# Retimed schedule for the fused GLA, short-conv and FFN block: new weight interleave, staged gpsimd loads paced by weight casts, decay gate clamp moved to ScalarE

A Trainium2 kernel in Tile, reviewed for correctness before it was run.

## The reference

~~~python
import jax, jax.numpy as jnp
from jax import lax
import numpy as np
D_MODEL = 2048
BATCH = 1
SEQ = 256
DEPTH = 1
GLA_HEADS = 4
GLA_KEY_DIM = D_MODEL // 2
GLA_VALUE_DIM = D_MODEL
GLA_HEAD_K = GLA_KEY_DIM // GLA_HEADS
GLA_HEAD_V = GLA_VALUE_DIM // GLA_HEADS
GK_RANK = 16
GATE_LOGIT_NORMALIZER = 16.0
CHUNK = 64
CONV_WIDTH = D_MODEL
CONV_K = 3
FFN_HIDDEN = ((8 * D_MODEL + 3 * 256 - 1) // (3 * 256)) * 256
EPS = 1e-6
IN_SPLITS = [
    GLA_KEY_DIM,
    GLA_KEY_DIM,
    GLA_VALUE_DIM,
    GLA_VALUE_DIM,
    GK_RANK,
    CONV_WIDTH,
    CONV_WIDTH,
    CONV_WIDTH,
    D_MODEL,
    D_MODEL,
]
IN_COLS = int(sum(IN_SPLITS))
SPLIT_IDX = [int(i) for i in np.cumsum(IN_SPLITS)[:-1]]
kernel_name = "hybrid_gla_shortconv_gated_merge"
def rmsnorm(x, w):
    xf = x.astype(jnp.float32)
    y = xf * lax.rsqrt(jnp.mean(xf * xf, axis=-1, keepdims=True) + EPS)
    return (y * w.astype(jnp.float32)).astype(x.dtype)
def gla_chunked(q, k, v, log_g):
    b_, s, h, dk = q.shape
    dv = v.shape[-1]
    n = s // CHUNK
    f32 = jnp.float32
    def chunks(t):
        return t.astype(f32).reshape(b_, n, CHUNK, h, t.shape[-1]).transpose(1, 0, 3, 2, 4)
    qc = chunks(q) * (dk ** -0.5)
    kc = chunks(k)
    vc = chunks(v)
    gc = chunks(log_g)
    bcum = jnp.cumsum(gc, axis=3)
    b_last = bcum[..., -1:, :]
    q_dec = qc * jnp.exp(bcum)
    k_dec = kc * jnp.exp(-bcum)
    k_to_end = kc * jnp.exp(b_last - bcum)
    causal = jnp.tril(jnp.ones((CHUNK, CHUNK), dtype=bool))
    scores = jnp.einsum('nbhik,nbhjk->nbhij', q_dec, k_dec)
    scores = jnp.where(causal, scores, 0.0)
    o_intra = jnp.einsum('nbhij,nbhjv->nbhiv', scores, vc)
    def step(state, inp):
        q_d, k_e, v_n, decay = inp
        o_inter = jnp.einsum('bhik,bhkv->bhiv', q_d, state)
        state = state * decay[:, :, 0, :, None] + jnp.einsum('bhjk,bhjv->bhkv', k_e, v_n)
        return state, o_inter
    state0 = jnp.zeros((b_, h, dk, dv), f32)
    _, o_inter = lax.scan(step, state0, (q_dec, k_to_end, vc, jnp.exp(b_last)))
    o = o_intra + o_inter
    return o.transpose(1, 0, 3, 2, 4).reshape(b_, s, h, dv)
def causal_depthwise_conv(u, w):
    s = u.shape[1]
    up = jnp.pad(u, ((0, 0), (CONV_K - 1, 0), (0, 0)))
    return sum(up[:, j:j + s, :] * w[j] for j in range(CONV_K))
def hybrid_mixer(h, w_in, w_gk_up, b_gk_up, gla_norm_w, conv_w, w_out):
    b_, s, _ = h.shape
    proj = jnp.einsum('bsd,de->bse', h, w_in)
    (q, k, v, g_out, gk_low, gate_b, gate_c, xc, merge_a, merge_b) = jnp.split(proj, SPLIT_IDX, axis=-1)
    gk = jnp.einsum('bsr,rk->bsk', gk_low, w_gk_up) + b_gk_up
    log_g = jax.nn.log_sigmoid(gk.astype(jnp.float32)) / GATE_LOGIT_NORMALIZER
    o = gla_chunked(q.reshape(b_, s, GLA_HEADS, GLA_HEAD_K),
                    k.reshape(b_, s, GLA_HEADS, GLA_HEAD_K),
                    v.reshape(b_, s, GLA_HEADS, GLA_HEAD_V),
                    log_g.reshape(b_, s, GLA_HEADS, GLA_HEAD_K))
    o = rmsnorm(o, gla_norm_w).astype(h.dtype)
    y_a = (o * jax.nn.silu(g_out.reshape(b_, s, GLA_HEADS, GLA_HEAD_V))).reshape(b_, s, GLA_VALUE_DIM)
    y_b = gate_b * causal_depthwise_conv(gate_c * xc, conv_w)
    merged = jax.nn.sigmoid(merge_a) * y_a + jax.nn.sigmoid(merge_b) * y_b
    return jnp.einsum('bse,ed->bsd', merged, w_out)
def swiglu(h, w_gate_up, w_down):
    gu = jnp.einsum('bsd,df->bsf', h, w_gate_up)
    gate, up = jnp.split(gu, [FFN_HIDDEN], axis=-1)
    return jnp.einsum('bsf,fd->bsd', jax.nn.silu(gate) * up, w_down)
def setup_inputs(seed: int = 0) -> dict:
    key = jax.random.key(seed)
    ks = jax.random.split(key, 12)
    f32 = jnp.float32
    nrm = lambda k, shape, scale: jax.random.normal(k, shape, f32) * scale
    return {
        "x": nrm(ks[0], (BATCH, SEQ, D_MODEL), 1.0),
        "mix_norm_w": 1.0 + nrm(ks[1], (DEPTH, D_MODEL), 0.02),
        "w_in": nrm(ks[2], (DEPTH, D_MODEL, IN_COLS), D_MODEL ** -0.5),
        "w_gk_up": nrm(ks[3], (DEPTH, GK_RANK, GLA_KEY_DIM), GK_RANK ** -0.5),
        "b_gk_up": nrm(ks[4], (DEPTH, GLA_KEY_DIM), 0.1),
        "gla_norm_w": 1.0 + nrm(ks[5], (DEPTH, GLA_HEAD_V), 0.02),
        "conv_w": nrm(ks[6], (DEPTH, CONV_K, CONV_WIDTH), CONV_K ** -0.5),
        "w_out": nrm(ks[7], (DEPTH, D_MODEL, D_MODEL), D_MODEL ** -0.5),
        "ffn_norm_w": 1.0 + nrm(ks[8], (DEPTH, D_MODEL), 0.02),
        "w_gate_up": nrm(ks[9], (DEPTH, D_MODEL, 2 * FFN_HIDDEN), D_MODEL ** -0.5),
        "w_down": nrm(ks[10], (DEPTH, FFN_HIDDEN, D_MODEL), FFN_HIDDEN ** -0.5),
        "final_norm_w": 1.0 + nrm(ks[11], (D_MODEL,), 0.02),
    }
def reference(x, mix_norm_w, w_in, w_gk_up, b_gk_up, gla_norm_w, conv_w, w_out,
              ffn_norm_w, w_gate_up, w_down, final_norm_w):
    h = x
    for l in range(DEPTH):
        h = h + hybrid_mixer(rmsnorm(h, mix_norm_w[l]), w_in[l], w_gk_up[l], b_gk_up[l],
                             gla_norm_w[l], conv_w[l], w_out[l])
        h = h + swiglu(rmsnorm(h, ffn_norm_w[l]), w_gate_up[l], w_down[l])
    return rmsnorm(h, final_norm_w)
_drawn_inputs = setup_inputs
def setup_inputs(seed=0):
    import zlib
    import numpy as np
    out = dict(_drawn_inputs(seed))
    spreads = {}
    factors = {'b_gk_up': 4.433, 'gla_norm_w': 8.0, 'ffn_norm_w': 4.424, 'final_norm_w': 2.909}
    for name, (base, spread) in spreads.items():
        noise = np.random.default_rng([zlib.crc32(name.encode()), seed]).standard_normal(out[name].shape)
        drawn = base * np.exp(spread * noise) if base else spread * noise
        out[name] = __import__('jax').numpy.asarray(drawn.astype(out[name].dtype))
    for name, factor in factors.items():
        out[name] = (out[name] * factor).astype(out[name].dtype)
    return out
~~~

## The kernel before

This version passed the check below.

Parts that the change does not touch are left out, as marked.

~~~python
from contextlib import ExitStack
import concourse.bass as bass
import concourse.tile as tile
from concourse import mybir
from concourse._compat import with_exitstack
from concourse.masks import make_identity
F32 = mybir.dt.float32
F32R = mybir.dt.float32r
I8 = mybir.dt.int8
AF = mybir.ActivationFunctionType
ALU = mybir.AluOpType
AX = mybir.AxisListType
P = 128
T = 256
NT = T // P
D = 2048
KC = D // P
H = 4
DK = 256
DV = 512
C = 64
NCH = T // C
NM = 1024 // P
RANK = 16
FF = 5632
EPS = 1e-6
PIECE = 1024
# ... lines 28 to 37 left out
def plan():
# ... lines 39 to 49 left out
    for n in range(4):
        groups.append((f"wo{n}", "w_out", 0, KC, n * 512, 512))
    for p, (f0, f1) in enumerate(PARTS):
        for f in range(f0, f1):
            groups.append((f"fg{f}", "w_gu", 0, KC, f * 512, 512))
            groups.append((f"fu{f}", "w_gu", 0, KC, FF + f * 512, 512))
        for n, (c0, w) in enumerate(DOWN[p]):
            groups.append((f"dn{p}_{n}", "w_dn", f0 * 512, (f1 - f0) * 4, c0, w))
    return groups
PARTS = ((0, 3), (3, 6), (6, 9), (9, 11))
WHOLE = ((0, 512), (512, 512), (1024, 512), (1536, 512))
DOWN = (WHOLE, WHOLE, WHOLE, ((0, 512), (512, 512), (1024, 512), (1536, 256), (1792, 256)))
PLAIN_IN = ("v0", "v1", "g0", "ma0", "g1", "gb0", "mb0", "ma1", "gb1", "mb1", "g2", "ma2", "gb2", "mb2", "gb3", "mb3")
PAIRS_IN = (("k2", "q2"), ("v2", "v3"), ("gc0", "xc0"), ("gc1", "xc1"), ("gc2", "xc2"), ("gc3", "xc3"), ("g3", "ma3"))
PLACE = (4, 0, 4, 0, 0, 0, 0)
LEAD = 6
SEVENS = (3, 4, 5, 6, 7, 9, 10)
DEAL = {
    "k2": "00100 10010 01110 01010 00101000",
    "v2": "10100 11110 01200 00210 10000100",
    "gc0": "10011 00201 21111 22121 00210001",
    "gc1": "01110 11111 01002 00210 00010001",
    "gc2": "10110 12211 11202 11110 01000111",
    "gc3": "01111 01121 01001 11201 00111010",
    "g3": "30100 00100 00210 01201 00000000",
    "fg0": "00313 02123 00130 10100 12000110",
    "fg3": "01111 01111 01111 01111 00000000",
    "fg4": "01111 01111 01111 01110 00000000",
    "fg5": "00211 01110 01210 10300 00000100",
    "fg6": "01111 01111 02101 00021 00000000",
    "fg7": "01111 00111 01211 01111 00000000",
# ... lines 81 to 83 left out
PLAIN = (1, 2, (0, (0, 1, 2)), (1, (3, 4, 5)), 8, (2, (6, 7, 8)))
def piece_list():
    out = []
    for key, mat, r0, nk, c0, w in plan():
        n = PIECE // w
        out.append([(key, mat, r0 + k * P, k, min(n, nk - k), c0, w) for k in range(0, nk, n)])
    return [p for two in zip(out[0], out[1]) for p in two] + [p for g in out[2:] for p in g]
def seven_list(pair):
    out = [(what, q) for q in range(4) for what in ("11", "t1", "t3", "t2", "t4")]
    twos = (("21", 0), ("21", 1), ("22", 0), ("21", 2), ("22", 1), ("21", 3), ("22", 2), ("22", 3))
    return [(pair, e) for e in out + list(twos)]
def deal_of(pair):
    return pair and [int(n) for n in DEAL[pair[0]].replace(" ", "")]
def mixed(pair, eights, gaps):
    assert sum(gaps) == len(eights)
    out, put = [], 0
    for e, n in zip(seven_list(pair), gaps):
# ... lines 101 to 112 left out
def block_of(key):
    return int((key[0] if isinstance(key, tuple) else key)[2:])
def down_of(part, n, f):
    first = 4 * (f - PARTS[part][0])
    return [(f"dn{part}_{n}", k) for k in range(first, first + 4, PIECE // DOWN[part][n][1])]
# ... lines 118 to 144 left out
def block_kernel(ctx, tc, x, xt, cols_in, gkw_in, gku_in, gnw, conv_w, finw, w_in, w_out, w_gu, w_dn, out):
# ... lines 146 to 148 left out
    const = ctx.enter_context(tc.tile_pool(name="const", bufs=1))
    wraw = ctx.enter_context(tc.tile_pool(name="wraw", bufs=6))
    whi = ctx.enter_context(tc.tile_pool(name="whi", bufs=6))
    wlo = ctx.enter_context(tc.tile_pool(name="wlo", bufs=5))
    aT = ctx.enter_context(tc.tile_pool(name="aT", bufs=1))
    sT = ctx.enter_context(tc.tile_pool(name="sT", bufs=1))
    psum = ctx.enter_context(tc.tile_pool(name="psum", bufs=1, space=bass.MemoryType.PSUM))
    turn = {"b": 0, "ax": 0, "of": 6}
    def bank(shape, name, tag=None):
# ... lines 158 to 160 left out
        return psum.tile(shape, F32, tag=tag, name=name)
# ... lines 162 to 168 left out
    LOOK = 5
    stream = stream_list()
    index, rows = {}, {}
    for key, mat, _, k0, n, _, w in piece_list():
        index[(key, k0)] = (mat, rows.get(mat, 0), n, w)
        rows[mat] = rows.get(mat, 0) + 1
    ready = {}
    hooks = {}
    count = {"loaded": 0, "used": 0, "tick": 0}
    pending = []
    held = {}
    halfway = []
    def fetch(key, k0, pool=wraw, tag="raw"):
        mat, j, n, w = index[(key, k0)]
        raw = pool.tile([P, n, w], F32, tag=tag, name=tag, bufs={"x": 1, "y": 2}.get(tag))
        nc.sync.dma_start(raw, mats[mat][j].rearrange("p (k c) -> p k c", c=w))
        return raw
    def high(raw, piece, a=0, b=None):
        hi, n = piece[0], piece[2]
        ks = slice(a, b or n)
        nc.scalar.copy(hi[:, ks, :], raw[:, ks, :])
    def low(raw, piece, a=0, b=None):
        hi, lo, n = piece
        ks = slice(a, b or n)
        nc.vector.tensor_tensor(out=lo[:, ks, :], in0=raw[:, ks, :], in1=hi[:, ks, :].bitcast(F32), op=ALU.subtract)
    def sum_of(pair, what, q):
        one, two = pair
        if what == "21":
            return fetch(one, 4 * q + 2)
        if what == "22":
            return fetch(two, 4 * q + 2)
        if what == "11":
            if pair == ("gc0", "xc0") and q == 0:
                held["pool"] = CoverPool()
            held["y"] = fetch(one, 4 * q, held["pool"], "y")
            return held["y"]
        y = held["y"]
        if what == "t1":
            held["x"] = fetch(two, 4 * q, held["pool"], "x")
            raw = wraw.tile([P, 2, 512], F32, tag="raw", name="raw")
            nc.vector.tensor_tensor(out=raw, in0=y, in1=held["x"], op=ALU.add)
            return raw
        x = held["x"]
        other = y if what == "t2" else fetch(two if what == "t3" else one, 4 * q + 2)
        raw = wraw.tile([P, 2, 512], F32, tag="raw", name="raw")
        nc.vector.tensor_tensor(out=raw, in0=x, in1=other, op=ALU.add)
        held["x"] = raw
        return raw
    def load_piece():
        i = count["loaded"]
        count["loaded"] += 1
        if i < len(stream):
# ... lines 221 to 225 left out
            else:
                mat, j, n, w = index[(key, k0)]
                raw = wraw.tile([P, n, w], F32, tag="raw", name="raw")
                step = n // 2 if i < 2 else n
            piece = [whi.tile([P, n, w], F32R, tag="hi", name="hi"), None, n]
# ... lines 231 to 233 left out
            else:
                if i < 2:
                    piece[1] = wlo.tile([P, n, w], F32R, tag="lo", name="lo")
# ... lines 237 to 251 left out
    def finish_low():
        raw, piece, key, k0 = halfway.pop(0)
        piece[1] = wlo.tile([P, piece[2], PIECE // piece[2]], F32R, tag="lo", name="lo")
        low(raw, piece)
        ready[(key, k0)] = piece
    def later(delay, fn):
        pending.append((count["tick"] + delay, fn))
    def tick():
# ... lines 260 to 269 left out
    count["gap"] = 2
    def one_at_a_time(delay, fn):
        spaced.append((count["tick"] + delay, fn))
    def take(key, k0):
# ... lines 274 to 297 left out
    written = set()
    def whole(hi, lo, name):
        def part(t, k):
            assert (name, k // 4) in written
            return hi[:, k, t * P:(t + 1) * P], lo[:, k, t * P:(t + 1) * P]
        return part
    def blocks(hi, lo, name):
        def part(t, k):
            assert (name, k // 4, t) in written
            return hi[k // 4][:, k % 4, t * P:(t + 1) * P], lo[k // 4][:, k % 4, t * P:(t + 1) * P]
        return part
    def eights(key, a, done, tags=None):
        mine = tags or [lent.pop(0) for _ in range(NT)]
        ps = [bank([P, 512], f"{key}_{t}", tag) for t, tag in enumerate(mine)]
# ... lines 312 to 325 left out
    def sevens(name, pool, a, s, second, done, tags=None):
# ... lines 327 to 331 left out
        for _ in range(28):
            piece, (what, q) = yield
            first, last = q == 0, q == 3
            if what == "11":
                quad(pa, lambda j: a(0, 4 * q + j), piece, first, last)
                if last:
                    v2 = pool().tile([P, 512], F32, tag="v2", name="v2")
# ... lines 339 to 343 left out
            elif what == "t2":
                quad(pc, lambda j: s(1, q, j), piece, first, last)
                if last:
                    u[1] = second(1) if second else pc
                    nc.vector.tensor_tensor(out=v2, in0=pc, in1=v2, op=ALU.subtract)
                    v3 = pool().tile([P, 512], F32, tag="v3", name="v3")
# ... lines 350 to 375 left out
    def sums(tiles, name):
        hi, lo = tiles
        def part(s, q, j):
            assert (name, q) in written
            return hi[:, q, s, j, :], lo[:, q, s, j, :]
# ... lines 381 to 400 left out
    cols = const.tile([P, 40], F32, name="cols")
    mixc, bgk, ffc = cols[:, 0:16], cols[:, 16:24], cols[:, 24:40]
    omain = ctx.enter_context(tc.tile_pool(name="omain", bufs=1))
    gla = ExitStack()
    gpool = gla.enter_context(tc.tile_pool(name="gpool", bufs=1))
    warm = gpool.tile([P, 512], mybir.dt.bfloat16, tag="sch", name="warm", bufs=2)
    nc.vector.memset(warm, 0.0)
    spare = const.tile([P, 2], F32, name="spare")
# ... lines 409 to 413 left out
    gw = gpool.tile([P, KC, P], F32R, tag="bc", name="gw")
    nc.gpsimd.memset(gw.bitcast(F32)[:, :, 32:P], 0.0)
    gkr = gpool.tile([P, KC, RANK], F32, tag="kq", name="gkr")
    xh = aT.tile([P, KC, T], F32R, tag="ah", name="xh")
    xl = aT.tile([P, KC, T], F32R, tag="al", name="xl")
# ... lines 419 to 442 left out
    xs = [gpool.tile([P, NM, T], F32, tag=tag, name="xs") for tag in ("ek", "eq")]
# ... lines 444 to 459 left out
    def transpose_gain(q, hi, lo, tiles):
        raw = dpool.tile([P, 4, T], F32, tag="sg7", name="hraw")
        for m in range(2):
            ps = lend([P, 2, T], "tr")
            for j in range(2):
                for t in range(NT):
                    c = 4 * q + 2 * m + j
                    nc.tensor.transpose(out=ps[:, j, t * P:(t + 1) * P], in_=h[:, t, c * P:(c + 1) * P], identity=ident)
            for j in range(2):
                c = 4 * q + 2 * m + j
                nc.scalar.activation(raw[:, 2 * m + j, :], ps[:, j, :], AF.Copy, scale=ffc[:, c:c + 1])
        cs = slice(4 * q, 4 * q + 4)
        nc.scalar.copy(hi[:, cs, :], raw)
        nc.vector.tensor_tensor(out=lo[:, cs, :], in0=raw, in1=hi[:, cs, :].bitcast(F32), op=ALU.subtract)
        sum_blocks(raw, q, tiles, dpool.tile([P, 4, 2, P], F32, tag="sg8", name="hsum"))
        written.update((("h", q), ("hs", q)))
    def transpose_block(src, t, hi, lo, name):
        ps = lend([P, 4, P], "trb")
        for j in range(4):
            nc.tensor.transpose(out=ps[:, j, :], in_=src[:, j * P:(j + 1) * P], identity=ident)
        ts = slice(t * P, (t + 1) * P)
        nc.scalar.copy(hi[:, :, ts], ps)
        nc.vector.tensor_tensor(out=lo[:, :, ts], in0=ps, in1=hi[:, :, ts].bitcast(F32), op=ALU.subtract)
        written.add((*name, t))
    gk_ps = aux([P, T], "gk_ps")
    def gk_chunks(k0):
        for k in range(k0, k0 + 4):
            nc.tensor.matmul(gk_ps, lhsT=gw[:, k, :], rhs=xl[:, k, :], start=k == 0, stop=False)
            nc.tensor.matmul(gk_ps, lhsT=gw[:, k, :], rhs=xh[:, k, :], start=False, stop=k == KC - 1)
    ident = const.tile([P, P], F32, name="ident")
    ones = const.tile([P, P], F32, name="ones")
    eps = const.tile([P, 1], F32, name="eps")
    mask = gpool.tile([P, NT, P], I8, name="mask")
    restart = gpool.tile([P, T], F32, name="restart")
    ssx4 = const.tile([P, NT, 4], F32, name="ssx4")
    ssx = const.tile([P, NT], F32, name="ssx")
    r1 = const.tile([P, NT], F32, name="r1")
    r1sq = const.tile([P, NT], F32, name="r1sq")
    r1q = const.tile([P, NT], F32, name="r1q")
    rb = gpool.tile([P, T], F32, name="rb")
    gnb = gpool.tile([P, DV], F32, name="gnb")
    gku = gpool.tile([P, NT * DV], F32, tag="vl", name="gku")[0:96, :]
    gus = gpool.tile([P, NT * DV], F32R, tag="vh", name="gus")[0:96, :]
    gkl = gpool.tile([P, 3 * P], F32, tag="scr", name="gkl")[0:32, 0:T]
    gks = gpool.tile([P, 3 * P], F32R, tag="scl", name="gks", bufs=2)[0:96, 0:T]
    xq = {}
    def load_x(j):
        xq[j] = gpool.tile([P, NT, 512], F32, tag=("exk", "exq")[j % 2], name="xq")
        nc.sync.dma_start(xq[j], xv[:, :, j * 512:(j + 1) * 512])
    def load_rest():
        nc.sync.dma_start(gku, gku_in)
        nc.sync.dma_start(gnb, gnw.to_broadcast([P, DV]))
    def make_constants():
        make_identity(nc, ident)
        nc.gpsimd.memset(ones, 1.0)
        nc.gpsimd.memset(eps, EPS)
        maskf = gpool.tile([P, P], F32, tag="sch", name="maskf", bufs=2)
        nc.gpsimd.affine_select(out=maskf, in_=ones, pattern=[[1, P]], compare_op=ALU.is_ge,
                                fill=0.0, base=0, channel_multiplier=-1)
        for t in range(NT):
            nc.vector.tensor_copy(mask[:, t, :], maskf)
        nc.gpsimd.memset(restart, 1.0)
        nc.gpsimd.memset(restart.rearrange("p (n c) -> p n c", c=C)[:, :, 0:1], 0.0)
    def x_squares(j):
        for t in range(NT):
            square_sum(xq[j][:, t, :], ssx4[:, t, j:j + 1], xq[j][:, t, :])
    def x_rstd():
        nc.vector.tensor_reduce(out=ssx, in_=ssx4, axis=AX.X, op=ALU.add)
        rstd_of(ssx, D, r1)
        nc.vector.tensor_tensor(out=r1sq, in0=r1, in1=r1, op=ALU.mult)
        nc.vector.tensor_scalar(out=r1q, in0=r1, scalar1=DK ** -0.5, scalar2=None, op0=ALU.mult)
    def spread_rstd():
        rb_ps = aux([P, T], "rb_ps")
        for t in range(NT):
            spread = gpool.tile([P, P], F32, tag="sch", name="spread", bufs=2)
            nc.vector.tensor_scalar(out=spread, in0=ones, scalar1=r1[:, t:t + 1], scalar2=None, op0=ALU.mult)
            nc.tensor.matmul(rb_ps[:, t * P:(t + 1) * P], lhsT=spread, rhs=ident, start=True, stop=True)
        nc.vector.tensor_copy(rb, rb_ps)
    def split_up():
        nc.scalar.copy(gus, gku)
        nc.vector.tensor_tensor(out=gus[64:96, :], in0=gku[64:96, :], in1=gus[64:96, :].bitcast(F32),
                                op=ALU.subtract)
    later(3, make_constants)
    for j in range(4):
        later(H_AT[j], lambda j=j: load_x(j))
        later(SQ_AT[j], lambda j=j: x_squares(j))
    later(6, load_rest)
    later(9, split_up)
    later(11, x_rstd)
    later(12, spread_rstd)
    rows = {}
    def keep_rows(key, t, ps, pool, tag):
        if t == 0:
            rows[key] = pool.tile([P, NT, 512], F32, tag=tag, name="rows")
        nc.scalar.activation(rows[key][:, t, :], ps, AF.Copy, scale=(r1 if key[0] == "k" else r1q)[:, t:t + 1])
    def decayed(what, half, t, src):
        ps = lend([P, 4, P], "turned")
        for m in range(4):
            nc.tensor.transpose(out=ps[:, m, :], in_=src[:, m * P:(m + 1) * P], identity=ident)
        ms, ts = slice(4 * half, 4 * half + 4), slice(t * P, (t + 1) * P)
        by = [(eq if what == "q" else ek)[:, ms, ts]]
        if t == (what == "q"):
            by.append(across[what][:, ms])
        for e in by:
            nc.vector.tensor_tensor(out=e, in0=e, in1=ps, op=ALU.mult)
    def split_low():
        nc.vector.tensor_tensor(out=gkl, in0=gk_ps[0:32, :], in1=rb[0:32, :], op=ALU.mult)
        nc.scalar.copy(gks[0:32, :], gkl)
        nc.vector.tensor_tensor(out=gks[32:64, :], in0=gkl, in1=gks[0:32, :].bitcast(F32), op=ALU.subtract)
        nc.scalar.copy(gks[64:96, :], gkl)
    za = zm = bc = eq = ek = None
    def decay_logits(m0):
        nonlocal za, zm
        if za is None:
            za = gpool.tile([P, NM, T], F32, tag="ek", name="za")
            zm = gpool.tile([P, NM, T], F32, tag="eq", name="zm")
        zp = aux([P, 2, T], "zp")
        for j in range(2):
            nc.tensor.matmul(zp[:, j, :], lhsT=gus[:, (m0 + j) * P:(m0 + j + 1) * P], rhs=gks, start=True, stop=True)
        for j in range(2):
            m = m0 + j
            nc.scalar.activation(za[:, m, :], zp[:, j, :], AF.Abs, bias=bgk[:, m:m + 1])
            nc.vector.tensor_scalar(out=zm[:, m, :], in0=zp[:, j, :], scalar1=bgk[:, m:m + 1], scalar2=0.0,
                                    op0=ALU.add, op1=ALU.min)
    inv = 1.0 / 16.0
    def ch(n):
        return bc[:, :, n * C:(n + 1) * C]
    def last(n):
        return bc[:, :, (n + 1) * C - 1:(n + 1) * C].to_broadcast([P, NM, C])
    def log_decay():
        nc.scalar.activation(za, za, AF.Ln)
        nc.vector.tensor_tensor(out=zm, in0=zm, in1=za, op=ALU.add)
    def sum_decay(m0):
        nonlocal bc
        if bc is None:
            bc = gpool.tile([P, NM, T], F32, tag="bc", name="bc")
        for m in range(m0, m0 + 4):
            nc.vector.tensor_tensor_scan(out=bc[:, m, :], data0=restart, data1=zm[:, m, :],
                                         initial=0.0, op0=ALU.mult, op1=ALU.add)
    first_exp = []
    def halves(tile):
        v = tile.rearrange("p m (t n c) -> p m t n c", n=2, c=C)
        return v[:, :, :, 0, :], v[:, :, :, 1, :]
    def exponential(out, scale):
        for o, i in zip(halves(out), (halves(eq)[0], halves(bc)[1])):
            ins = nc.scalar.activation(o, i, AF.Exp, scale=scale)
            pin(ins)
        first_exp.append(ins.ins)
    def tables_within():
        nonlocal eq, ek
        eq = gpool.tile([P, NM, T], F32, tag="eq", name="eq")
        ek = gpool.tile([P, NM, T], F32, tag="ek", name="ek")
        for n in (0, 2):
            nc.vector.tensor_tensor(out=eq[:, :, n * C:(n + 1) * C], in0=ch(n), in1=last(n), op=ALU.subtract)
        exponential(ek, -inv)
    across = {}
    def tables_across():
        exk = across["k"] = gpool.tile([P, NM, P], F32, tag="exk", name="exk")
        exq = across["q"] = gpool.tile([P, NM, P], F32, tag="exq", name="exq")
        nc.gpsimd.tensor_tensor(out=exk[:, :, 0:C], in0=last(0), in1=ch(0), op=ALU.subtract)
        nc.gpsimd.tensor_tensor(out=exk[:, :, 0:C], in0=exk[:, :, 0:C], in1=last(1), op=ALU.add)
        nc.gpsimd.tensor_tensor(out=exk[:, :, C:P], in0=last(1), in1=ch(1), op=ALU.subtract)
        nc.gpsimd.tensor_tensor(out=exq[:, :, C:P], in0=ch(3), in1=last(2), op=ALU.add)
        with tc.issue_after(first_exp[-1]):
            nc.scalar.activation(exk, exk, AF.Exp, scale=inv)
            nc.scalar.activation(exq[:, :, 0:C], ch(2), AF.Exp, scale=inv)
            nc.scalar.activation(exq[:, :, C:P], exq[:, :, C:P], AF.Exp, scale=inv)
    def at(tick, fn):
        later(tick - count["tick"], fn)
    at(13, split_low)
    for i in range(4):
        at(14 + i // 2, lambda i=i: decay_logits(2 * i))
    at(17, lambda: nc.scalar.activation(za, za, AF.Sigmoid))
    at(19, log_decay)
    at(20, lambda: sum_decay(0))
    at(21, lambda: sum_decay(4))
    at(22, tables_within)
    at(23, lambda: exponential(eq, inv))
    at(25, tables_across)
    xsums = (sT.tile([P, 4, 4, 2, P], F32R, tag="sh", name="sh"), sT.tile([P, 4, 4, 2, P], F32R, tag="sl", name="sl"))
    def x_blocks(q):
        work = omain.tile([P, 4, 2, P], F32, tag="m0", name="m0")
        raw = xs[q // 2][:, 4 * (q % 2):4 * (q % 2) + 4, :]
        sum_blocks(raw, q, xsums, work)
        written.add(("xs", q))
    for q in range(4):
        at(X_AT[q], lambda q=q: x_blocks(q))
    class HeadsPool:
        def tile(self, shape, dtype, tag, name, bufs=None):
            if tag == "v2":
                return gpool.tile(shape, dtype, tag=tag, name=name)
            return omain.tile(shape, dtype, tag="m3" if tag == "y" else "m2", name=name)
    class CoverPool:
        def tile(self, shape, dtype, tag, name, bufs=None):
            return gpool.tile(shape, dtype, tag="eq" if tag == "y" else "ek", name=name)
    heads_pool = held["pool"] = HeadsPool()
    first = mm_first(gk_chunks)
    lent[:] = ["b5", "ax0", "ax1"]
    for n, key in enumerate(("k0", "q0")):
        for t in range(NT):
            later(ROWS_AT + n, lambda key=key, n=n, t=t: keep_rows(key, t, first[key][t], omain, f"m{n}"))
    sc = {}
    def scores(i):
        ps = lend([P, 3, P], "sc_ps")
        ms = (2 * i, 2 * i + 1)
        for t in range(NT):
            ts = slice(t * P, (t + 1) * P)
            for j, m in enumerate(ms):
                nc.tensor.matmul(ps[:, t, :], lhsT=ek[:, m, ts], rhs=eq[:, m, ts], start=j == 0, stop=j == 1)
        for j, m in enumerate(ms):
            nc.tensor.matmul(ps[:, 2, :], lhsT=across["k"][:, m, :], rhs=across["q"][:, m, :], start=j == 0, stop=j == 1)
        raw = gpool.tile([P, 3, P], F32, tag="scr", name="scr")
# ... lines 672 to 674 left out
        sh = gpool.tile([P, 3, P], F32R, tag="sch", name="sch", bufs=2)
        nc.scalar.copy(sh, raw)
        sl = gpool.tile([P, 3, P], F32R, tag="scl", name="scl", bufs=2)
# ... lines 678 to 680 left out
    sso = const.tile([P, NT, H], F32, name="sso")
    ro = const.tile([P, NT, H], F32, name="ro")
    def attend(i, t, tag=None):
        sh, sl = sc[i]
        vh, vl = split_v[i]
        if i not in o:
            o[i] = omain.tile([P, NT, DV], F32, tag=f"m{i}", name="o")
# ... lines 688 to 706 left out
    def place_values(i):
        if i % 2:
            two = gpool.tile([P, 2, NT, DV], F32R, tag="bc", name="two")
            split_v[i] = [two[:, n] for n in range(2)]
        else:
            split_v[i] = [gpool.tile([P, NT, DV], F32R, tag=tag, name=tag) for tag in ("vh", "vl")]
# ... lines 713 to 718 left out
    def attend_all(i):
        tick = count["tick"]
        tick = max(tick, SCORES_AT[i])
        for t in range(NT):
            at(tick + ATTEND_AT[t], lambda t=t: attend(i, t))
        at(tick + ATTEND_AT[2], lambda: head_norm(i))
    def pair_values(t, two, three):
        if t == 1:
# ... lines 727 to 730 left out
        if t == 0:
            for i in (2, 3):
                later(i - 1, lambda i=i: attend(i, 0))
                later(i - 1, lambda i=i: attend(i, 1, "b4"))
                later(i, lambda i=i: head_norm(i))
            later(4, open_gates)
    def pair_rows(t, one, two):
        both = gpool.tile([P, 2, 512], F32, tag="kq", name="rows")
        for n, (what, src) in enumerate((("k", one), ("q", two))):
            nc.scalar.activation(both[:, n, :], src, AF.Copy, scale=(r1 if what == "k" else r1q)[:, t:t + 1])
            later(1 + n, lambda n=n, what=what: decayed(what, 1, t, both[:, n, :]))
        if t == 0:
            for i in (2, 3):
                later(i + 1, lambda i=i: scores(i))
    for n, (what, t) in enumerate((("k", 0), ("k", 1), ("q", 0), ("q", 1))):
        at(DECAY_AT + n, lambda what=what, t=t: decayed(what, 0, t, rows[f"{what}0"][:, t, :]))
    for i in (0, 1):
        at(SCORES_AT[i], lambda i=i: scores(i))
    def begin_head(key):
        if key == ("k2", "q2"):
            return sevens(key[0], lambda: heads_pool, xa, sums(xsums, "xs"), None, pair_rows, ("b4", "b0", "b2", "b1", "b3"))
        if isinstance(key, tuple):
            return sevens(key[0], lambda: heads_pool, xa, sums(xsums, "xs"), None, pair_values, ("b1", "b3", "b4", "b2", "b0"))
        return eights(key, xa, lambda t, ps: values(int(key[1]), t, ps))
    ew = None
    oside = None
    mix = ExitStack()
    mh, ml = [None] * 4, [None] * 4
    us, ya, sb, merge_at = {}, {}, {}, {}
    taps = {}
    def load_taps(i):
        taps[i] = ew.tile([P, 3, 512], F32, tag="taps", name="taps")
        nc.gpsimd.dma_start(taps[i], conv_w[:, :, i * 512:(i + 1) * 512].to_broadcast([P, 3, 512]))
    def conv(i):
        u = us[i]
        moved = {}
        def move(d):
            v = moved[d] = ew.tile([P, NT, 512], F32, tag=f"u{d}", name=f"u{d}")
            nc.gpsimd.memset(v[0:d, 0, :], 0.0)
            nc.gpsimd.dma_start(v[d:112 + d, :, :], u[0:112, :, :])
            nc.gpsimd.dma_start(v[112 + d:128, :, :], u[112:128 - d, :, :])
            nc.gpsimd.dma_start(v[0:d, 1, :], u[128 - d:128, 0, :])
        def step(n):
            u1, u2 = moved[1], moved[2]
            dst, by, op = ((u1, 1, ALU.mult), (u2, 0, ALU.mult), (u, 2, ALU.mult), (u1, u2, ALU.add), (u, u1, ALU.add))[n]
            if isinstance(by, int):
                by = taps[i][:, by:by + 1, :].to_broadcast([P, NT, 512])
            pin(nc.vector.tensor_tensor(out=dst, in0=dst, in1=by, op=op))
            if n == 2 and i < 3:
                later(TAPS_AT, lambda: load_taps(i + 1))
        for d in (1, 2):
            later(MOVE_AT[d - 1], lambda d=d: move(d))
        for n in range(5):
            later(CONV_AT[i] + CONV_STEP[i] * n, lambda n=n: step(n))
    def merge(i, ts):
        v = sb[i][:, ts, :]
        pin(nc.vector.tensor_tensor(out=v, in0=v, in1=us[i][:, ts, :], op=ALU.mult))
        def add():
            pin(nc.vector.tensor_tensor(out=v, in0=v, in1=o[i][:, ts, :], op=ALU.add))
            mh[i] = omain.tile([P, 4, T], F32R, tag=f"m{i}", name="mh")
            ml[i] = oside.tile([P, 4, T], F32R, tag=f"m{i}", name="ml")
            for t in range(ts.start, ts.stop):
                one_at_a_time(TURN_AT[i], lambda t=t: transpose_block(sb[i][:, t, :], t, mh[i], ml[i], ("m", i)))
        later(1, add)
    def gated(dst, t, ps):
        nc.scalar.activation(ps, ps, AF.Sigmoid, scale=r1[:, t:t + 1])
        nc.vector.tensor_tensor(out=dst[:, t, :], in0=dst[:, t, :], in1=ps, op=ALU.mult)
    halves_of = {i: 1 + ((f"g{i}", f"ma{i}") in PAIRS_IN) for i in range(4)}
    def both(i):
        halves_of[i] -= 1
        if not halves_of[i]:
            at(max(count["tick"] + 1, merge_at.get(i, 0)), lambda: merge(i, slice(0, NT)))
    def gate(key):
        i = int(key[-1])
        def done(t, ps):
# ... lines 806 to 810 left out
            elif key[:-1] == "gb":
                if t == 0:
                    sb[i] = ew.tile([P, NT, 512], F32, tag="sb", name="sb")
# ... lines 814 to 821 left out
    def gate_pair(pair):
        i = int(pair[0][-1])
        def second(t):
            to, tag = {"gc": (us, "u"), "gb": (sb, "sb")}[pair[0][:-1]]
            if i not in to:
                to[i] = ew.tile([P, NT, 512], F32, tag=tag, name=tag)
# ... lines 828 to 849 left out
    def open_gates():
        nonlocal ew, oside
        gla.close()
        oside = ctx.enter_context(tc.tile_pool(name="oside", bufs=1))
        held["pool"] = ctx.enter_context(tc.tile_pool(name="xy", bufs=1))
        ew = mix.enter_context(tc.tile_pool(name="ew", bufs=1))
# ... lines 856 to 860 left out
    def begin(key):
        if key[0][0] in "kqv":
            return begin_head(key)
        if isinstance(key, tuple):
            return sevens(key[0], lambda: ew, xa, sums(xsums, "xs"), *gate_pair(key))
        return eights(key, xa, gate(key), tags_of(key))
    for _ in run(order, begin):
        pass
    hh = aT.tile([P, KC, T], F32R, tag="ah", name="hh")
    hl = aT.tile([P, KC, T], F32R, tag="al", name="hl")
    hsums = (sT.tile([P, 4, 4, 2, P], F32R, tag="sh", name="sh"), sT.tile([P, 4, 4, 2, P], F32R, tag="sl", name="sl"))
    ssh = const.tile([P, NT, 4], F32, name="ssh")
    turn["of"] = 5
    def residual(n, t, ps):
        cs = slice(n * 512, (n + 1) * 512)
        nc.vector.tensor_tensor(out=h[:, t, cs], in0=ps, in1=h[:, t, cs], op=ALU.add)
        square_sum(h[:, t, cs], ssh[:, t, n:n + 1], ps)
        if t == 0:
            return
        later(1, lambda: transpose_gain(n, hh, hl, hsums))
        if n == 3:
            later(2, ffn_rstd)
    def read_h():
        nonlocal dpool, h
        mix.close()
        dpool = ctx.enter_context(tc.tile_pool(name="dpool", bufs=1))
        h = dpool.tile([P, NT, D], F32, name="h")
        for j in range(4):
            (nc.gpsimd if j else nc.sync).dma_start(h[:, :, j * 512:(j + 1) * 512], xv[:, :, j * 512:(j + 1) * 512])
    later(7, read_h)
    po = mm_tok("wo0", KC, 512, blocks(mh, ml, "m"))
    r2 = const.tile([P, NT], F32, name="r2")
    def ffn_rstd():
        s = const.tile([P, NT], F32, name="ssh2")
        nc.vector.tensor_reduce(out=s, in_=ssh, axis=AX.X, op=ALU.add)
        rstd_of(s, D, r2)
    for t in range(NT):
        residual(0, t, po[t])
    nd = len(DOWN[-1])
    ssf = const.tile([P, NT, nd], F32, name="ssf")
    ov = out.rearrange("(t p) d -> p t d", p=P)
    def finish(t):
        c0, w = DOWN[-1][-1]
        part = const.tile([P, 1], F32, name=f"part{t}")
        nc.vector.tensor_reduce(out=part, in_=ssf[:, t, 0:nd - 1], axis=AX.X, op=ALU.add)
        nc.vector.tensor_scalar(out=part, in0=part, scalar1=1.0 / D, scalar2=EPS, op0=ALU.mult, op1=ALU.add)
        end = dpool.tile([P, w], F32, tag="u1", name="end")
        nc.vector.tensor_tensor(out=end, in0=h[:, t, c0:], in1=finb[:, c0:], op=ALU.mult)
        r3 = const.tile([P, 1], F32, name=f"r3_{t}")
        nc.scalar.activation(r3, ssf[:, t, nd - 1:nd], AF.Sqrt, bias=part, scale=1.0 / D)
        nc.vector.reciprocal(r3, r3)
        def scaled(a, b, src=None):
            src = h[:, t, a:b] if src is None else src
            nc.vector.tensor_scalar(out=h[:, t, a:b], in0=src, scalar1=r3, scalar2=None, op0=ALU.mult)
        def store(queue, a, b):
            queue.dma_start(ov[:, t, a:b], h[:, t, a:b])
# ... lines 917 to 934 left out
    def act_of(f):
        if f not in act:
            j = f % 4
            act[f] = (omain.tile([P, 4, T], F32R, tag=f"m{j}", name="acth"),
                      oside.tile([P, 4, T], F32R, tag=f"m{j}", name="actl"))
        return act[f]
    def put(delay, f, src, t):
        one_at_a_time(max(delay, free_at.get(f - 4, 0) - count["tick"]), lambda: transpose_block(src, t, *act_of(f), ("act", f)))
    def hidden_act(part):
        def pair(t, k):
            f = PARTS[part][0] + k // 4
# ... lines 946 to 963 left out
    def hidden(key):
# ... lines 965 to 969 left out
        if isinstance(key, tuple):
            sg = dpool.tile([P, NT, 512], F32, tag="sg7", name="sg7")
            def second(t):
                return dpool.tile([P, 512], F32, tag="u1", name="u1")
# ... lines 974 to 978 left out
        def gate_done(t, ps):
            if key[:2] == "fg":
                if t == 0:
                    held["sg"] = dpool.tile([P, NT, 512], F32, tag="sg8", name="sg8")
# ... lines 983 to 993 left out
    finb = sT.tile([P, D], F32, tag="sh", name="finb")
# ... lines 995 to 1003 left out
    def summed(n, t):
        c0, w = DOWN[part][n]
        cs = slice(c0, c0 + w)
        nc.vector.tensor_tensor(out=h[:, t, cs], in0=pd[n][t], in1=h[:, t, cs], op=ALU.add)
        square_sum(h[:, t, cs], ssf[:, t, n:n + 1], pd[n][t])
        if n < nd - 1:
            nc.vector.tensor_tensor(out=h[:, t, cs], in0=h[:, t, cs], in1=finb[:, cs], op=ALU.mult)
    for e in order:
        key, k0 = e
        n = int(key.split("_")[1])
        if e == of[n][0]:
            pd[n] = [bank([P, DOWN[part][n][1]], f"{key}_{t}") for t in range(NT)]
        piece = take(key, k0)
        if n >= nd - 2:
# ... lines 1018 to 1024 left out
    for t in range(NT):
        for n in (nd - 2, nd - 1):
            for g in of[n]:
                products(n, t, g, kept[g])
            summed(n, t)
        finish(t)
    assert not pending and not spaced and not ready and count["loaded"] == len(stream) + 1
TURN_AT = (4, 2, 15, 2)
CONV_AT = (15, 17, 14, 12)
CONV_STEP = (3, 1, 2, 4)
MOVE_AT = (0, 4)
TAPS_AT = 1
DECAY_AT = 27
SCORES_AT = (32, 37)
ROWS_AT = 2
ATTEND_AT = (3, 6, 9)
X_AT = (6, 12, 10, 13)
H_AT = (2, 4, 6, 8)
SQ_AT = (5, 7, 9, 11)
WARM = (512,) * 9 + (128,) * 7
_OUTS = [((256, 2048), "float32")]
def _layout(inputs):
    import numpy as np
    f = {k: np.asarray(v)[0] for k, v in inputs.items() if k != "final_norm_w"}
    x = np.ascontiguousarray(f["x"])
    arrays = {
        "x": x,
        "xt": x.T.reshape(KC, P, T).transpose(1, 0, 2).reshape(P, KC * T),
        "cols": np.concatenate(
            [f["mix_norm_w"].reshape(KC, P).T, f["b_gk_up"].reshape(NM, P).T, f["ffn_norm_w"].reshape(KC, P).T], axis=1
        ),
        "gkw": f["w_in"][:, GK0:GK0 + RANK].reshape(KC, P, RANK).transpose(1, 0, 2).reshape(P, KC * RANK),
        "gku": np.concatenate([f["w_gk_up"]] * 6, axis=0),
        "gnw": f["gla_norm_w"].reshape(1, DV),
        "conv_w": f["conv_w"].reshape(1, 3, D),
        "finw": np.asarray(inputs["final_norm_w"]).reshape(1, D),
    }
# ... lines 1062 to 1071 left out
def kernel(**inputs):
# ... lines 1073 to 1079 left out
    for name, a in _layout(inputs).items():
        arrays[f"in_{name}_dram"] = a
        args.append(nc.dram_tensor(f"in_{name}_dram", a.shape, _mybir.dt.from_np(a.dtype), kind="ExternalInput").ap())
    for i, (shape, dtype) in enumerate(_OUTS):
        dt = _mybir.dt.from_np(_np.dtype(dtype))
        args.append(nc.dram_tensor(f"out_{i}_dram", shape, dt, kind="ExternalOutput").ap())
# ... lines 1086 to 1090 left out
~~~

## The change

The change rebalances the kernel's tick schedule so that side work no longer crowds the weight stream. The interleave of plain and seven-product pieces is redealt, and the decay, score, attention, convolution and transpose steps get new ticks, with asserts guarding the order of the decay, score and attention steps. Large gpsimd transfers (conv taps, the large shifted copies) are cut into parts, and these parts and the four loads of the residual `h` are each tied to a recent weight cast through `paced`. The negative part of the gate logit is now computed on ScalarE as a Relu with a negated bias, and subtracted later.

~~~diff
--- before.py
+++ after.py
@@ -60,19 +60,19 @@
 WHOLE = ((0, 512), (512, 512), (1024, 512), (1536, 512))
 DOWN = (WHOLE, WHOLE, WHOLE, ((0, 512), (512, 512), (1024, 512), (1536, 256), (1792, 256)))
 PLAIN_IN = ("v0", "v1", "g0", "ma0", "g1", "gb0", "mb0", "ma1", "gb1", "mb1", "g2", "ma2", "gb2", "mb2", "gb3", "mb3")
 PAIRS_IN = (("k2", "q2"), ("v2", "v3"), ("gc0", "xc0"), ("gc1", "xc1"), ("gc2", "xc2"), ("gc3", "xc3"), ("g3", "ma3"))
-PLACE = (4, 0, 4, 0, 0, 0, 0)
+PLACE = (8, 0, 4, 0, 0, 0, 0)
 LEAD = 6
 SEVENS = (3, 4, 5, 6, 7, 9, 10)
 DEAL = {
-    "k2": "00100 10010 01110 01010 00101000",
-    "v2": "10100 11110 01200 00210 10000100",
-    "gc0": "10011 00201 21111 22121 00210001",
-    "gc1": "01110 11111 01002 00210 00010001",
-    "gc2": "10110 12211 11202 11110 01000111",
-    "gc3": "01111 01121 01001 11201 00111010",
-    "g3": "30100 00100 00210 01201 00000000",
+    "k2": "00101 00110 02000 10120 00001000",
+    "v2": "10100 11100 01200 00210 10000100",
+    "gc0": "10001 11101 01111 12021 00210001",
+    "gc1": "10200 11110 10201 00210 00010001",
+    "gc2": "10110 11211 01402 11110 01000111",
+    "gc3": "00111 01221 00001 03201 00111010",
+    "g3": "30000 00200 00210 01200 00000100",
     "fg0": "00313 02123 00130 10100 12000110",
     "fg3": "01111 01111 01111 01111 00000000",
     "fg4": "01111 01111 01111 01110 00000000",
     "fg5": "00211 01110 01210 10300 00000100",
@@ -185,9 +185,13 @@
         return raw
     def high(raw, piece, a=0, b=None):
         hi, n = piece[0], piece[2]
         ks = slice(a, b or n)
-        nc.scalar.copy(hi[:, ks, :], raw[:, ks, :])
+        held["cast"] = nc.scalar.copy(hi[:, ks, :], raw[:, ks, :])
+    def paced(ins):
+        tc.add_manual_dep(
+            ins.ins, held["cast"].ins.name,
+            mybir.DependencyInfo(mybir.DependencyClass.Sync, mybir.DependencyReason.DATA), reason="paced")
     def low(raw, piece, a=0, b=None):
         hi, lo, n = piece
         ks = slice(a, b or n)
         nc.vector.tensor_tensor(out=lo[:, ks, :], in0=raw[:, ks, :], in1=hi[:, ks, :].bitcast(F32), op=ALU.subtract)
@@ -488,8 +492,9 @@
             nc.tensor.matmul(gk_ps, lhsT=gw[:, k, :], rhs=xh[:, k, :], start=False, stop=k == KC - 1)
     ident = const.tile([P, P], F32, name="ident")
     ones = const.tile([P, P], F32, name="ones")
     eps = const.tile([P, 1], F32, name="eps")
+    nbgk = const.tile([P, NM], F32, name="nbgk")
     mask = gpool.tile([P, NT, P], I8, name="mask")
     restart = gpool.tile([P, T], F32, name="restart")
     ssx4 = const.tile([P, NT, 4], F32, name="ssx4")
     ssx = const.tile([P, NT], F32, name="ssx")
@@ -512,8 +517,9 @@
     def make_constants():
         make_identity(nc, ident)
         nc.gpsimd.memset(ones, 1.0)
         nc.gpsimd.memset(eps, EPS)
+        nc.scalar.activation(nbgk, bgk, AF.Copy, scale=-1.0)
         maskf = gpool.tile([P, P], F32, tag="sch", name="maskf", bufs=2)
         nc.gpsimd.affine_select(out=maskf, in_=ones, pattern=[[1, P]], compare_op=ALU.is_ge,
                                 fill=0.0, base=0, channel_multiplier=-1)
         for t in range(NT):
@@ -527,14 +533,16 @@
         nc.vector.tensor_reduce(out=ssx, in_=ssx4, axis=AX.X, op=ALU.add)
         rstd_of(ssx, D, r1)
         nc.vector.tensor_tensor(out=r1sq, in0=r1, in1=r1, op=ALU.mult)
         nc.vector.tensor_scalar(out=r1q, in0=r1, scalar1=DK ** -0.5, scalar2=None, op0=ALU.mult)
-    def spread_rstd():
+    spread = {}
+    def spread_rstd(t):
+        spread[t] = gpool.tile([P, P], F32, tag="sch", name="spread", bufs=2)
+        nc.vector.tensor_scalar(out=spread[t], in0=ones, scalar1=r1[:, t:t + 1], scalar2=None, op0=ALU.mult)
+    def rows_rstd():
         rb_ps = aux([P, T], "rb_ps")
         for t in range(NT):
-            spread = gpool.tile([P, P], F32, tag="sch", name="spread", bufs=2)
-            nc.vector.tensor_scalar(out=spread, in0=ones, scalar1=r1[:, t:t + 1], scalar2=None, op0=ALU.mult)
-            nc.tensor.matmul(rb_ps[:, t * P:(t + 1) * P], lhsT=spread, rhs=ident, start=True, stop=True)
+            nc.tensor.matmul(rb_ps[:, t * P:(t + 1) * P], lhsT=spread[t], rhs=ident, start=True, stop=True)
         nc.vector.tensor_copy(rb, rb_ps)
     def split_up():
         nc.scalar.copy(gus, gku)
         nc.vector.tensor_tensor(out=gus[64:96, :], in0=gku[64:96, :], in1=gus[64:96, :].bitcast(F32),
@@ -545,9 +553,11 @@
         later(SQ_AT[j], lambda j=j: x_squares(j))
     later(6, load_rest)
     later(9, split_up)
     later(11, x_rstd)
-    later(12, spread_rstd)
+    for t in range(NT):
+        later(11, lambda t=t: spread_rstd(t))
+    later(14, rows_rstd)
     rows = {}
     def keep_rows(key, t, ps, pool, tag):
         if t == 0:
             rows[key] = pool.tile([P, NT, 512], F32, tag=tag, name="rows")
@@ -578,18 +588,17 @@
             nc.tensor.matmul(zp[:, j, :], lhsT=gus[:, (m0 + j) * P:(m0 + j + 1) * P], rhs=gks, start=True, stop=True)
         for j in range(2):
             m = m0 + j
             nc.scalar.activation(za[:, m, :], zp[:, j, :], AF.Abs, bias=bgk[:, m:m + 1])
-            nc.vector.tensor_scalar(out=zm[:, m, :], in0=zp[:, j, :], scalar1=bgk[:, m:m + 1], scalar2=0.0,
-                                    op0=ALU.add, op1=ALU.min)
+            nc.scalar.activation(zm[:, m, :], zp[:, j, :], AF.Relu, scale=-1.0, bias=nbgk[:, m:m + 1])
     inv = 1.0 / 16.0
     def ch(n):
         return bc[:, :, n * C:(n + 1) * C]
     def last(n):
         return bc[:, :, (n + 1) * C - 1:(n + 1) * C].to_broadcast([P, NM, C])
     def log_decay():
         nc.scalar.activation(za, za, AF.Ln)
-        nc.vector.tensor_tensor(out=zm, in0=zm, in1=za, op=ALU.add)
+        nc.vector.tensor_tensor(out=zm, in0=za, in1=zm, op=ALU.subtract)
     def sum_decay(m0):
         nonlocal bc
         if bc is None:
             bc = gpool.tile([P, NM, T], F32, tag="bc", name="bc")
@@ -625,20 +634,19 @@
             nc.scalar.activation(exq[:, :, 0:C], ch(2), AF.Exp, scale=inv)
             nc.scalar.activation(exq[:, :, C:P], exq[:, :, C:P], AF.Exp, scale=inv)
     def at(tick, fn):
         later(tick - count["tick"], fn)
-    at(13, split_low)
+    at(14, split_low)
     for i in range(4):
-        at(14 + i // 2, lambda i=i: decay_logits(2 * i))
-    at(17, lambda: nc.scalar.activation(za, za, AF.Sigmoid))
-    at(19, log_decay)
-    at(20, lambda: sum_decay(0))
-    at(21, lambda: sum_decay(4))
-    at(22, tables_within)
-    at(23, lambda: exponential(eq, inv))
-    at(25, tables_across)
+        at(15 + i // 2, lambda i=i: decay_logits(2 * i))
+    assert ATTEND_AT[2] >= max(ATTEND_AT) and 16 < TABLES_AT[0] and list(TABLES_AT) == sorted(set(TABLES_AT)) and max(X_AT) < 15
+    assert min(DECAY_AT[:2]) > TABLES_AT[5] and min(DECAY_AT[2:]) > TABLES_AT[6] and min(SCORES_AT) > max(DECAY_AT)
+    for n, fn in enumerate((lambda: nc.scalar.activation(za, za, AF.Sigmoid), log_decay, lambda: sum_decay(0), lambda: sum_decay(4),
+                            tables_within, lambda: exponential(eq, inv), tables_across)):
+        at(TABLES_AT[n], fn)
     xsums = (sT.tile([P, 4, 4, 2, P], F32R, tag="sh", name="sh"), sT.tile([P, 4, 4, 2, P], F32R, tag="sl", name="sl"))
     def x_blocks(q):
+        assert ("x", q) in written
         work = omain.tile([P, 4, 2, P], F32, tag="m0", name="m0")
         raw = xs[q // 2][:, 4 * (q % 2):4 * (q % 2) + 4, :]
         sum_blocks(raw, q, xsums, work)
         written.add(("xs", q))
@@ -741,10 +749,10 @@
             later(1 + n, lambda n=n, what=what: decayed(what, 1, t, both[:, n, :]))
         if t == 0:
             for i in (2, 3):
                 later(i + 1, lambda i=i: scores(i))
-    for n, (what, t) in enumerate((("k", 0), ("k", 1), ("q", 0), ("q", 1))):
-        at(DECAY_AT + n, lambda what=what, t=t: decayed(what, 0, t, rows[f"{what}0"][:, t, :]))
+    for n, (what, t) in enumerate((("k", 1), ("q", 0), ("k", 0), ("q", 1))):
+        at(DECAY_AT[n], lambda what=what, t=t: decayed(what, 0, t, rows[f"{what}0"][:, t, :]))
     for i in (0, 1):
         at(SCORES_AT[i], lambda i=i: scores(i))
     def begin_head(key):
         if key == ("k2", "q2"):
@@ -759,28 +767,36 @@
     us, ya, sb, merge_at = {}, {}, {}, {}
     taps = {}
     def load_taps(i):
         taps[i] = ew.tile([P, 3, 512], F32, tag="taps", name="taps")
-        nc.gpsimd.dma_start(taps[i], conv_w[:, :, i * 512:(i + 1) * 512].to_broadcast([P, 3, 512]))
+        def part(j):
+            paced(nc.gpsimd.dma_start(
+                taps[i][:, j:j + 1, :], conv_w[:, j:j + 1, i * 512:(i + 1) * 512].to_broadcast([P, 1, 512])))
+        for n, j in enumerate((1, 0, 2)):
+            later(TAP_AT[n], lambda j=j: part(j))
     def conv(i):
         u = us[i]
         moved = {}
-        def move(d):
-            v = moved[d] = ew.tile([P, NT, 512], F32, tag=f"u{d}", name=f"u{d}")
-            nc.gpsimd.memset(v[0:d, 0, :], 0.0)
-            nc.gpsimd.dma_start(v[d:112 + d, :, :], u[0:112, :, :])
-            nc.gpsimd.dma_start(v[112 + d:128, :, :], u[112:128 - d, :, :])
-            nc.gpsimd.dma_start(v[0:d, 1, :], u[128 - d:128, 0, :])
+        def move(d, half):
+            if not half:
+                moved[d] = ew.tile([P, NT, 512], F32, tag=f"u{d}", name=f"u{d}")
+                nc.gpsimd.memset(moved[d][0:d, 0, :], 0.0)
+            v = moved[d]
+            a, b = ((0, 64), (64, 112))[half]
+            paced(nc.gpsimd.dma_start(v[a + d:b + d, :, :], u[a:b, :, :]))
+            if half:
+                nc.gpsimd.dma_start(v[112 + d:128, :, :], u[112:128 - d, :, :])
+                nc.gpsimd.dma_start(v[0:d, 1, :], u[128 - d:128, 0, :])
         def step(n):
             u1, u2 = moved[1], moved[2]
             dst, by, op = ((u1, 1, ALU.mult), (u2, 0, ALU.mult), (u, 2, ALU.mult), (u1, u2, ALU.add), (u, u1, ALU.add))[n]
             if isinstance(by, int):
                 by = taps[i][:, by:by + 1, :].to_broadcast([P, NT, 512])
             pin(nc.vector.tensor_tensor(out=dst, in0=dst, in1=by, op=op))
             if n == 2 and i < 3:
                 later(TAPS_AT, lambda: load_taps(i + 1))
-        for d in (1, 2):
-            later(MOVE_AT[d - 1], lambda d=d: move(d))
+        for n in range(4):
+            later(MOVE_AT[n], lambda n=n: move(1 + n // 2, n % 2))
         for n in range(5):
             later(CONV_AT[i] + CONV_STEP[i] * n, lambda n=n: step(n))
     def merge(i, ts):
         v = sb[i][:, ts, :]
@@ -884,11 +900,13 @@
         nonlocal dpool, h
         mix.close()
         dpool = ctx.enter_context(tc.tile_pool(name="dpool", bufs=1))
         h = dpool.tile([P, NT, D], F32, name="h")
+        def part(j):
+            paced(nc.gpsimd.dma_start(h[:, :, j * 512:(j + 1) * 512], xv[:, :, j * 512:(j + 1) * 512]))
         for j in range(4):
-            (nc.gpsimd if j else nc.sync).dma_start(h[:, :, j * 512:(j + 1) * 512], xv[:, :, j * 512:(j + 1) * 512])
-    later(7, read_h)
+            later(READ_AT[j], lambda j=j: part(j))
+    later(6, read_h)
     po = mm_tok("wo0", KC, 512, blocks(mh, ml, "m"))
     r2 = const.tile([P, NT], F32, name="r2")
     def ffn_rstd():
         s = const.tile([P, NT], F32, name="ssh2")
@@ -1028,18 +1046,21 @@
                 products(n, t, g, kept[g])
             summed(n, t)
         finish(t)
     assert not pending and not spaced and not ready and count["loaded"] == len(stream) + 1
-TURN_AT = (4, 2, 15, 2)
-CONV_AT = (15, 17, 14, 12)
-CONV_STEP = (3, 1, 2, 4)
-MOVE_AT = (0, 4)
+TURN_AT = (7, 3, 12, 2)
+CONV_AT = (15, 15, 15, 12)
+CONV_STEP = (3, 4, 2, 4)
+MOVE_AT = (1, 3, 5, 10)
+READ_AT = (0, 4, 8, 12)
+TAP_AT = (0, 2, 7)
 TAPS_AT = 1
-DECAY_AT = 27
-SCORES_AT = (32, 37)
+DECAY_AT = (28, 26, 30, 30)
+TABLES_AT = (18, 20, 21, 22, 23, 24, 28)
+SCORES_AT = (35, 33)
 ROWS_AT = 2
-ATTEND_AT = (3, 6, 9)
-X_AT = (6, 12, 10, 13)
+ATTEND_AT = (3, 9, 9)
+X_AT = (6, 12, 11, 13)
 H_AT = (2, 4, 6, 8)
 SQ_AT = (5, 7, 9, 11)
 WARM = (512,) * 9 + (128,) * 7
 _OUTS = [((256, 2048), "float32")]
~~~

## The check

The check is the build for the chip, then a run in the instruction-level simulator with its race detector on. The run must end, and the outputs must be finite and agree with the reference within bounds. The ways it can end:

A. it passes
B. a data race: two accesses to the same memory (SBUF, PSUM or DRAM) that nothing orders, a PSUM bank conflict among them
C. a semaphore race: a wait that different increments can meet, or an increment or clear that is not ordered with a wait and can change what the wait sees
D. deadlock or hang: instructions wait on each other for ever, whether the build finds the cycle, the simulator stops, or the run times out
E. NaN or inf turns up in an output or on the way
F. wrong values: finite, but they differ from the reference by more than the check allows
G. a read of memory that was never written or still holds another tile's data, or an access out of bounds
H. the build refuses the kernel: no space, an operand or instruction that the hardware rules do not allow, or a check of the builder such as low-precision accumulation
I. the chip stops the program with an error

## The review, before the run

**Piece counts.** `PLAIN_IN` has 16 groups of 8 pieces, 128 in all. The new deals sum to 11, 13, 20, 16, 24, 20 and 12, which is 116. `PLACE` adds 8 + 4, giving 128. The old split was 120 + 8. `assert sum(gaps) == len(eights)` should hold.

**Gate numerics.** `Relu(-z - b)` equals `-min(z + b, 0)`, and `za - zm` replaces `zm + za`. The Trainium skill's page "ScalarE: Activation LUTs" gives `func(scale * in + bias)` with one rounding, so the value does not change. `nbgk` is written at tick 3 and first read at 15. It reads `cols`, whose gain columns the first pieces of x should already need.

**Front-end order.** At tick 11 `x_squares(3)`, `x_rstd` and both `spread_rstd` run in insertion order. The old code already relied on that order at this tick. `spread[0]` and `spread[1]` fill the two `sch` slots after `warm` and `maskf`, and the next `sch` user is `scores` at 33. `rows_rstd` is queued before `split_low` at 14, so `rb` is written before it is read. `xs` is last read at 13, and `za`/`zm` reuse its slots at 15.

**Tables and heads.** `eq` and `ek` are finished at 24. `q0` at 26 and `k1` at 28 need only those. `k0` and `q1` at 30 also need `across`, which is traced at 28. Scores run at 33 and 35. Head 0 attends at 38 and 44 and is normalised at 44, queued after its second attend. `v1` ends near tick 50, so head 1 ends near 59. Both precede `scores(2)` near 66, which reuses an `sch` slot.

**Early gates.** `g0` ends near tick 76, long after `head_norm(0)`. `ma0` now ends inside the v2 pair, before `open_gates` creates `ew`. Its callback is partly hidden. It is safe if it only scales `o[0]` in place, as `gated` suggests.

**Convolution.** The parts `[d:64+d]`, `[64+d:112+d]`, `[112+d:128]`, the wrap rows and the memset cover all of `u1` and `u2`. The last move is at +10 and the earliest step at +12. Conv 1 now ends at +31. `us[2]` is first requested about 38 ticks into gc2, so merge 1 at roughly +32 to +36 is traced first. `us[3]` is requested at about +34, before merge 2 at +37, but the old deal had the same order. `sb[3]` is written about 12 ticks into g3, after the `sb[2]` transposes at about 2 and 4. Taps arrive well before the next convolution.

**Pacing.** `paced` makes a DMA wait for a cast already traced. That cast waits on an older `hi` slot, hence on earlier matmuls, so no cycle appears. The data dependencies of the transfers remain tracked. `later(0)` called inside a tick needs that tick, or a `<=` on the next one. The old `MOVE_AT[0] = 0` makes this plausible.

**Residual load.** `h` parts are traced at about 6 or 7, 10, 14 and 18 ticks into wo. The residuals need them no earlier than 8, 16, 24 and 32.

**Least trusted place.** `later(6, read_h)` calls `mix.close()`, one tick earlier than before. If the g3 pair ends at tick N, merge 3 is at N+1, `add` at N+2 and the transposes of `sb[3]` at N+4 and N+6. The second may share its tick with the close of `ew`. If spaced work runs after pending work, that transpose reads a tile of a closed pool. Release follows all accessors, so ordering should survive unless the builder rejects the use. The order inside `tick()` is not shown.

**Space.** The visible tiles of the first phase come to about 212,450 of about 212,800 bytes per partition, taking about 208 KiB as usable. `nbgk` adds 32. This is tight but should fit.

**PSUM.** The aux rotation is unchanged. The four `zp` tiles are written at 15 and 16, before v0 takes its lent banks.

Chances: A 75%, B 3%, C 1%, D 5%, E 2%, F 3%, G 4%, H 6%, I 1%.

Forecast: A

## The result

The version passed the check. It also gave the right result on a Trainium2 chip.

## Which parts matter

Each of these was run through the same check:

- the change without its part at lines 531 to 583 (from `def spread_rstd():`) of the kernel before: gave wrong values ("output 0 (1, 256, 2048): relative error 1.259e+00 (under 2e-2 is asked for); farthest at (0, 199, 1111): 10.889440536499023 for -8.308450698852539")

## Why

**Gate logit: the one place a run decides.** The kernel needs log-sigmoid as `min(z + b, 0)` plus `ln(sigmoid(|z + b|))`.

- The new line `nc.scalar.activation(zm[:, m, :], zp[:, j, :], AF.Relu, scale=-1.0, bias=nbgk[:, m:m + 1])` stores `max(-z - b, 0)`. This is the old clamp with its sign turned.
- `nc.vector.tensor_tensor(out=zm, in0=za, in1=zm, op=ALU.subtract)` turns the sign back.

The run without lines 531 to 583 restored the old `op1=ALU.min` clamp. The subtract in `log_decay` lies outside that range and stayed. For a logit of -1 the right value is -1 - 0.313 = -1.313, while the mixed version gives -0.313 + 1 = +0.687. The decay then grows where it should shrink, and that run reported a relative error of 1.259. The same part also restored the old `spread_rstd`. By reading, that half is harmless: it writes `rb` at tick 12, before `split_low` at 14. It was not run alone.

**The negated bias.** `nc.scalar.activation(nbgk, bgk, AF.Copy, scale=-1.0)` is traced at tick 3 and first read at 15. `nbgk` has its own name in the `const` pool, so no other tile displaces it. Using `bgk` there unnegated would have given `max(-z + b, 0)`.

**Split row scale.** Both `spread` tiles stay live from tick 11 to the matmuls at 14, and `sch` has exactly `bufs=2`. The next `sch` user, `scores`, comes at 33. `rows_rstd` is queued before `at(14, split_low)`, so the write of `rb` is traced before its read, provided entries of one tick run in queue order.

**Decay order.** `decayed` touches `across` only `if t == (what == "q")`, which means k at t 0 and q at t 1. Those two now run at 30, after `tables_across` at 28. The other two, at 28 and 26, need only the tables finished at 24. The asserts on `DECAY_AT`, `TABLES_AT` and `SCORES_AT` state this. But for those asserts, giving an across pair a tick below 28 would have looked up `across` before it was filled.

**Convolution parts.** For each `d`, the ranges `d:64+d`, `64+d:112+d`, `112+d:128`, the memset and the wrapped rows cover the whole shifted tile.

- The last move is at +10 and the earliest step at +12. The in-place product on `u` is step 2, at the earliest 15 + 2·2 = +19, so every copy of `u` is traced before `u` changes.
- A second half moved later than the step that uses it would be ordered as a write after that read; a first half that late would leave `moved` without its entry.
- The taps arrive in the order 1, 0, 2, which is the order in which `step` uses them.

**Residual.** The parts of `h` start at about ticks 6, 10, 14 and 18 of the `w_out` stage, and each group of columns takes 8 pieces. Each part is therefore traced before `residual` reads its columns.

**Not settled.** No run isolates `paced`, the new `DEAL` and `PLACE`, the earlier `read_h`, or the split DMAs. The body of `tick()` is left out above, so queue order within a tick is inferred. The pass shows that these parts build and give no race together, but not how much slack each has.

## On a chip

A simulator pass leaves open whether ScalarE's table-based functions and the real timing of the paced DMAs behave as modelled; the Trainium skill's page "ScalarE: Activation LUTs" says the engine evaluates tables generated to per-function error budgets. Here the chip run gave the right result, which closes the question for that run; whether the pacing makes the kernel faster is not shown.

## The review in hindsight

The forecast of A was right. The deciding step on values was "`Relu(-z - b)` equals `-min(z + b, 0)`, and `za - zm` replaces `zm + za`": it paired the two edits, which lie in different functions, and the run that left out the Relu, along with the new `spread_rstd`, gave wrong values, as that pairing predicts. The checks of `across` against the new `DECAY_AT`, and of the moves against the steps, were worked from the tick numbers.

The place named as least trusted, the close of `ew` one tick earlier, did not fail. The review said openly that the order inside `tick()` is not shown, so that doubt could not be closed by reading.

One step is thinner than it looks. "`paced` makes a DMA wait for a cast already traced" takes the direction of the edge from the argument order of `add_manual_dep` without arguing it. The pass agrees with that reading but does not test it alone.

## What to carry to other kernels

When a change turns the sign of an intermediate, find every reader of it and check that each one turns the sign back. Here the producer and consumer sat in two functions, and restoring the old producer without the old consumer gave finite but wrong values. When work is only moved in a traced schedule, write down the tick of each buffer's last write and first read and compare them, since a read traced before its write is not repaired by the automatic ordering.
